# A change to a kernel

A Trainium2 kernel in Tile. Each change is traced through the code before it is run; then its result is given, and at the end why.

## The inputs

From the reference program:

~~~python
D_MODEL = 1024
BATCH = 1
SEQ = 256
DEPTH = 2
GRID_W = 64
CTX_LEN = 256
HEAD_DIM = 64
ATTN_BLOCK = 128
WINDOW = 128
ROPE_THETA = 10000.0
NORM_EPS = 1e-6
N_MOD = 9
N_BRANCHES = 3
D_FF = 2816
A_HEADS = 8
A_KV_HEADS = 2
B_HEADS = 8
B_KV_HEADS = 2
C_HEADS = 8
C_NOPE_DIM = 64
C_ROPE_DIM = 32
C_QK_DIM = C_NOPE_DIM + C_ROPE_DIM
C_V_DIM = 64
C_Q_RANK = 384
C_KV_RANK = 256
A_Q = A_HEADS * HEAD_DIM
A_KV = A_KV_HEADS * HEAD_DIM
B_Q = B_HEADS * HEAD_DIM
B_KV = B_KV_HEADS * HEAD_DIM
C_OUT = C_HEADS * C_V_DIM
KV_SPLITS = (A_KV, A_KV, B_KV, B_KV, C_KV_RANK, C_ROPE_DIM)
Q_SPLITS = (A_Q, B_Q, C_Q_RANK)
GATE_COLS = N_BRANCHES * D_MODEL
KV_COLS = sum(KV_SPLITS)
IN_COLS = KV_COLS + sum(Q_SPLITS) + GATE_COLS
kernel_name = "hybrid_gated_tri_attention_dit_block"
~~~

The reference program's inputs, by name, type and shape:

~~~text
x: float32 [1, 256, 1024]
c: float32 [1, 1024]
ctx: float32 [1, 256, 1024]
c_ctx: float32 [1024]
ada_w: float32 [2, 1024, 9216]
ada_b: float32 [2, 9216]
ffn1_norm: float32 [2, 1024]
ffn1_w_in: float32 [2, 1024, 5632]
ffn1_w_out: float32 [2, 2816, 1024]
mix_norm: float32 [2, 1024]
mix_w_in: float32 [2, 1024, 5280]
a_q_norm: float32 [2, 64]
a_k_norm: float32 [2, 64]
a_sink: float32 [2, 8]
b_q_norm: float32 [2, 64]
b_k_norm: float32 [2, 64]
c_q_lat_norm: float32 [2, 384]
c_w_uq: float32 [2, 384, 768]
c_kv_lat_norm: float32 [2, 256]
c_w_ukv: float32 [2, 256, 1024]
c_q_norm: float32 [2, 96]
c_k_norm: float32 [2, 96]
w_branch_a: float32 [2, 512, 1024]
w_branch_b: float32 [2, 512, 1024]
w_branch_c: float32 [2, 512, 1024]
mix_w_out: float32 [2, 1024, 1024]
ffn2_norm: float32 [2, 1024]
ffn2_w_in: float32 [2, 1024, 5632]
ffn2_w_out: float32 [2, 2816, 1024]
~~~

## The kernel

This version passes the check below. Parts that the changes do not touch are left out, as marked.

~~~python
from contextlib import ExitStack
import concourse.bass as bass
import concourse.tile as tile
from concourse import mybir
F32 = mybir.dt.float32
F32R = mybir.dt.float32r
AF = mybir.ActivationFunctionType
ALU = mybir.AluOpType
AX = mybir.AxisListType
PSUM = bass.MemoryType.PSUM
D = 1024
KD = 8
TX = 256
NT = 512
DEPTH = 2
# ... lines 16 to 19 left out
RW, WH, Q4 = 2, 8, 3
# ... lines 21 to 28 left out
HALF = (slice(0, 256), slice(256, 512))
G_AQ, G_AK, G_BQ, G_BK = 0, 128, 256, 384
G_CQ, G_CK = 512, 576
G_SINK = 640
# ... lines 33 to 40 left out
class Kernel:
# ... lines 42 to 53 left out
        self.first = None
        self.turns = -1
    def T(self, tag, shape, dt=F32, bufs=1):
        self.n += 1
        return self.sb.tile(shape, dt, name=f"{tag}_{self.n}", tag=tag, bufs=bufs)
    def P(self, tag, shape=(128, 512)):
        self.n += 1
        return self.ps.tile(list(shape), F32, name=f"p{tag}_{self.n}", tag=tag)
# ... lines 62 to 64 left out
    def small(self, tag, n):
        return self.T(tag, [128, n], bufs=4)
    def w(self, shape=(128, 512), dt=F32):
        return self.T("w", list(shape), dt, bufs=4)
    def pt(self, shape=(128, 512), dt=F32):
        return self.T("p", list(shape), dt, bufs=3)
# ... lines 71 to 76 left out
    def split(self, hi, lo, src, gain=None):
        if gain is None:
            self.nc.scalar.activation(out=hi, in_=src, func=AF.Copy)
            self.nc.vector.tensor_tensor(out=lo, in0=src, in1=hi.bitcast(F32), op=ALU.subtract)
        else:
            self.nc.scalar.activation(out=hi, in_=src, func=AF.Copy, scale=gain)
            self.nc.vector.scalar_tensor_tensor(
                out=lo, in0=src, scalar=gain, in1=hi.bitcast(F32), op0=ALU.mult, op1=ALU.subtract)
# ... lines 85 to 106 left out
    def fetch(self, name, at, n, part=512):
        nc = self.nc
        src = self.t[name][at]
        if name == "ffn_out":
            src = src.rearrange("p k m -> p (k m)")
        self.nchunk += 1
        if (self.start is not None or self.first) and self.nchunk % 2 == 0:
            raw = self.T("q4", [128, 1024], bufs=Q4)
            if self.start is not None:
                nc.gpsimd.tensor_copy(out=raw[0:1, 0:1], in_=self.start)
        else:
            raw = self.T("raw", [128, 1024], bufs=RW)
# ... lines 119 to 129 left out
        if self.late is None:
            nc.sync.dma_start(out=raw[:, :n], in_=src)
            for c in range(0, n, part):
                take(c)
        else:
            nc.sync.dma_start(out=raw[:, :512], in_=src[:, :512])
            take(0)
            self.late.append(second_half)
        return parts
    def block(self, parts, k):
        c = slice(k % 4 * 128, k % 4 * 128 + 128)
        return tuple(w[:, c] for w in parts[k // 4])
    def begin(self, ap):
        self.start = self.T("start", [1, 1], bufs=2)
        self.nc.gpsimd.tensor_copy(out=self.start, in_=ap.bitcast(F32))
    def setup(self):
# ... lines 146 to 150 left out
        nc.scalar.activation(out=self.cond[:, :, 0:2], in_=cin, func=AF.Silu)
        self.ident = cp.tile([128, 128], F32, name="ident")
        nc.sync.dma_start(out=self.ident, in_=t["ident"])
        self.identr = cp.tile([128, 128], F32R, name="identr")
        nc.vector.tensor_copy(out=self.identr, in_=self.ident)
# ... lines 156 to 166 left out
    def setup2(self, after):
        nc, t, cp = self.nc, self.t, self.cp
        mask = self.w((128, 256))
        nc.sync.dma_start(out=mask, in_=t["mask"])
        self.mask = cp.tile([128, 256], F32R, name="maskr")
        nc.vector.tensor_copy(out=self.mask, in_=mask)
        self.cs64 = cp.tile([128, 2, 2, 64], F32, name="cs64")
        nc.gpsimd.tensor_copy(out=self.cs64[0:1, 0, 0, 0:1], in_=after)
        nc.sync.dma_start(out=self.cs64, in_=t["cs64"])
        self.cs32 = cp.tile([128, 2, 2, 32], F32, name="cs32")
        nc.gpsimd.tensor_copy(out=self.cs32[0:1, 0, 0, 0:1], in_=after)
# ... lines 178 to 188 stand in the diff
        def load():
            n = len(raws)
            if n < len(todo):
                raw = self.T(("pth", "ptl")[n % 2], [128, D], bufs=2)
                nc.gpsimd.tensor_copy(out=raw[:, 0:1], in_=self.pace)
                nc.sync.dma_start(out=raw, in_=self.t["ada_t"][todo[n]])
                raws.append(raw)
        for _ in range(ADA_LOOK):
# ... lines 197 to 199 left out
        for l, m in mods:
            streams = 1 if l == DEPTH - 1 and m > 4 else 2
            o = self.mods[l][:, m]
            for j in range(KD):
                load()
                raw = raws[n]
                n += 1
                go = self.small("go", 1)
# ... lines 208 to 214 stand in the diff
            b = self.adab[:, l, m].unsqueeze(2).to_broadcast([128, KD, streams])
            nc.vector.tensor_tensor(out=o[:, :, :streams], in0=o[:, :, :streams], in1=b, op=ALU.add)
            self.set_gains(l, m, slice(0, KD), streams)
            yield
    def ada_product(self, acc, g, lhsT, rhs, first, last):
        g *= 32
        self.nc.tensor.matmul(acc[g:g + 32], lhsT=lhsT, rhs=rhs, start=first, stop=last, tile_position=(0, g))
    def ada_first(self, c, slots):
        acc = self.P("v", (128, 256))
        raws = []
        for k, raw in enumerate(slots):
            src = self.t["ada_w"][0, 0:2, k, :, c * 512:(c + 1) * 512]
            self.nc.sync.dma_start(out=raw.rearrange("p (m n) -> p m n", m=2), in_=src.rearrange("m p n -> p m n"))
        yield
        for k, raw in enumerate(slots):
            for g in range(4):
                self.ada_product(acc, g, self.cond[:, k], raw[:, g * 256:(g + 1) * 256], k == 0, k == KD - 1)
            yield
        yield from self.set_mods(acc, [(0, 0), (0, 1)], 4 * c, 2)
    def set_mods(self, acc, mods, k0, nj):
        nc = self.nc
        np_ = 64 * len(mods)
        ks = slice(k0, k0 + 2 * nj)
# ... lines 238 to 240 left out
        tr = self.P("v", (128, nj, 4, 32))
        for j in range(nj):
            nc.tensor.transpose(
                tr[:, j].rearrange("p g x -> p (g x)")[:, :np_], sb[:np_, j * 128:(j + 1) * 128], self.ident[:np_, :np_])
        for i, (l, m) in enumerate(mods):
            v = tr[:, :, 2 * i:2 * i + 2, 0:2].rearrange("p j g x -> p g j x")
            o = self.mods[l][:, m, ks]
            b = self.adab[:, l, m, ks].rearrange("p (c j) -> p c j", c=2).unsqueeze(3).to_broadcast([128, 2, nj, 2])
            nc.vector.tensor_tensor(out=o.rearrange("p (c j) x -> p c j x", c=2), in0=v, in1=b, op=ALU.add)
            self.set_gains(l, m, ks, 2)
        yield
    def set_gains(self, l, m, ks, streams):
        nc = self.nc
        o = self.mods[l][:, m, ks, :streams]
        n, which = divmod(m, 3)
        if which == 1:
            nc.vector.scalar_tensor_tensor(
                out=self.G[l][:, n, ks, :streams], in0=o, scalar=1.0,
                in1=self.gn[:, l, n, ks].unsqueeze(2).to_broadcast([128, ks.stop - ks.start, streams]),
                op0=ALU.add, op1=ALU.mult,
            )
        if which == 2:
            nc.vector.tensor_scalar(out=self.gate[l][:, n, ks, :streams], in0=o, scalar1=0.5, scalar2=None, op0=ALU.mult)
# ... lines 264 to 277 left out
    def sumsq(self, k, half):
        nc = self.nc
        src = self.x[k][:, HALF[half]]
# ... lines 281 to 289 left out
        self.hl = self.T("hl", [128, KD, NT], F32R)
    def norm(self, l, n, half, apply=True):
# ... lines 292 to 320 left out
        for _ in range(n):
            self.nc.tensor.matmul(out[:, :128], lhsT=self.ident, rhs=self.ident, start=True, stop=True)
    def modulate(self, l, n, half, k, R, v=None):
# ... lines 324 to 344 left out
    def add_x(self, l, n, d, half, acc, sq, old=None):
# ... lines 346 to 352 left out
    def col_product(self, wt, nk, rhs, acc, cols, ks=None):
# ... lines 354 to 357 left out
    def residual(self, l, n, weights, nk, rhs, halves, final, fill, after=None, old=None):
        self.need(l, 3 * n + 2)
        last = KD - 4 if final and len(halves) == 2 else KD
# ... lines 361 to 382 left out
        for half in halves if final else ():
# ... lines 384 to 405 left out
        for si, (t0, nt) in enumerate(SPLITS):
# ... lines 407 to 448 left out
    def tok_product(self, l, name, width, kc, raw, tts, tag=None):
# ... lines 450 to 452 left out
        for c in range(nch):
            nk = min(kc, KD - c * kc)
            chunks.append((c * kc, nk, self.chunk(name, (l, slice(None), slice(c * kc * width, (c * kc + nk) * width)), nk * width, width)))
        for p in range(0, len(tts), 2):
            pair = tts[p:p + 2]
# ... lines 458 to 473 left out
    def bc(self, ap, shape, axis):
        return ap.unsqueeze(axis).to_broadcast(shape)
    def rope_tables(self, l):
# ... lines 477 to 485 left out
        for c0, n, s in ((G_AQ, 128, 0.125), (G_BQ, 128, 0.125), (G_CQ, 64, 96.0 ** -0.5)):
# ... lines 487 to 489 left out
        for c0 in (G_CQ, G_CK):
            tb = self.T(f"tab{c0}", [128, 2, 2, 32])
            for cs in range(2):
                nc.gpsimd.tensor_tensor(
                    out=tb[:, :, cs], in0=self.cs32[:, :, cs],
                    in1=self.bc(g[:, c0 + 32 * cs:c0 + 32 + 32 * cs], [128, 2, 32], 1), op=ALU.mult)
            self.tab[c0] = tb
        self.nsink = self.T("nsink", [128, 8])
        nc.vector.tensor_scalar(out=self.nsink, in0=g[:, G_SINK:G_SINK + 8], scalar1=-1.0, scalar2=None, op0=ALU.mult)
    def rope_tables64(self, cols):
        g = self.gt
        for c0 in cols:
            tb = self.T(f"tab{c0 % 256}", [128, 2, 2, 64])
            for cs in range(2):
                self.nc.gpsimd.tensor_tensor(
                    out=tb[:, :, cs], in0=self.cs64[:, :, cs],
                    in1=self.bc(g[:, c0 + 64 * cs:c0 + 64 * cs + 64], [128, 2, 64], 1), op=ALU.mult)
            self.tab[c0] = tb
    def rope(self, t, tb, nh, nd, pool=False):
# ... lines 509 to 511 left out
        for a, b in ((0, hd), (hd, 0)):
            nc.gpsimd.tensor_tensor(
                out=sw[:, :, a:a + hd], in0=t[:, :, b:b + hd],
                in1=self.bc(tb[:, 1, a:a + hd], [128, nh, hd], 1), op=ALU.mult)
        eng = nc.gpsimd if pool else nc.vector
        eng.tensor_tensor(out=t, in0=t, in1=self.bc(tb[:, 0], [128, nh, nd], 1), op=ALU.mult)
        nc.vector.tensor_tensor(out=t, in0=t, in1=sw, op=ALU.add)
    def scale_heads(self, t, r, nh, nd):
        self.nc.vector.tensor_tensor(out=t, in0=t, in1=self.bc(r, [128, nh, nd], 2), op=ALU.mult)
    def gain_heads(self, t, c0, nh, nd):
        self.nc.vector.tensor_tensor(out=t, in0=t, in1=self.bc(self.gt[:, c0:c0 + nd], [128, nh, nd], 1), op=ALU.mult)
    def head_sumsq(self, t, nh, nd):
# ... lines 524 to 526 left out
        ss = self.small("ss", nh)
        nc.vector.tensor_reduce(out=ss, in_=sq, axis=AX.X, op=ALU.add)
        return ss
    def prep_heads(self, t, c0, tt, nh, rq=None):
        r = self.rsqrt_mean(self.head_sumsq(t, nh, 64), nh, 1.0 / 64, rq)
        if rq is None:
            self.scale_heads(t, r, nh, 64)
        if tt < 2:
            self.rope(t, self.tab[c0][:, tt], nh, 64, c0 == G_BQ)
# ... lines 536 to 545 stand in the diff
            self.rope_tables64((c0,))
# ... lines 547 to 665 stand in the diff
        self.at = 0
        for k in early:
            for f in preps[k]:
                f()
        lead()
        for i in range(min(depth, n)):
            fill()
            steps[i][0]()
        for j in range(n):
            self.at = j
# ... lines 676 to 680 left out
            steps[j][1]()
            if j + depth < n:
                steps[j + depth][0]()
            if j and steps[j - 1][2]:
                steps[j - 1][2]()
        self.at = n
        fill()
        if steps[-1][2]:
            steps[-1][2]()
    def up_product(self, lat, wts, nk, width, raw, tts):
        nc = self.nc
        for i, tt in enumerate(tts):
            acc = self.P("ds"[i % 2], (128, width))
            tk = slice(tt * 128, (tt + 1) * 128)
            for k in range(nk):
                hi, lo = wts[k]
                self.mm3(acc, (lat[0][k][:, tk], lat[1][k][:, tk]), (hi, lo), k == 0, k == nk - 1)
            if i % 2:
                nc.vector.tensor_copy(out=raw[:, tt], in_=acc)
            else:
                nc.scalar.activation(out=raw[:, tt], in_=acc, func=AF.Copy)
    def c_head(self, raw, h, tts, tag, out, gain=None):
        nc = self.nc
        cols = slice(0, len(tts) * 128)
        tr = self.P(tag)
        for tt in tts:
            nc.tensor.transpose(tr[:96, tt * 128:(tt + 1) * 128], raw[:, tt, h, 0:96], self.ident)
        self.split(out[0][:96, cols], out[1][:96, cols], tr[:96, cols], gain=gain)
    def latent_norm(self, l, raw, nd, c0, tts):
        nc = self.nc
        gain = self.pt((128, nd))
        nc.sync.dma_start(out=gain, in_=self.t["gains"][l, :, c0:c0 + nd])
        for tt in tts:
            src = raw[tt][:, :nd]
# ... lines 715 to 719 left out
    def latent_heads(self, raw, nd, tts, dst, between):
        cols = slice(0, len(tts) * 128)
        for k in range(nd // 128):
            tr = self.P("t")
            for tt in tts:
                self.nc.tensor.transpose(tr[:, tt * 128:(tt + 1) * 128], raw[tt][:, k * 128:(k + 1) * 128], self.ident)
            self.split(dst[0][k][:, cols], dst[1][k][:, cols], tr[:, cols])
            between()
    def rope_key(self, ckv):
# ... lines 729 to 731 left out
        for tt in range(4):
            kr = ckv[tt][:, 256:288]
            sq = self.w((128, 32))
            nc.scalar.activation(out=sq, in_=kr, func=AF.Square, accum_out=skr[:, tt:tt + 1])
# ... lines 736 to 740 left out
        nc.vector.tensor_scalar(out=skr, in0=skr, scalar1=1.0 / 96, scalar2=EPS, op0=ALU.mult, op1=ALU.add)
        return krg, skr
    def c_queries(self, l, qT, q, hf, qtts):
        wq = []
        for k0, nk in ((0, 2), (2, 1)):
            wq += self.chunk("w_uq", (l, hf, slice(None), slice(k0 * 384, (k0 + nk) * 384)), nk * 384, 384)
        self.up_product(qT, wq, 3, 384, q[:, :, 4 * hf:4 * hf + 4].rearrange("p t h d -> p t (h d)"), qtts)
    def c_keys(self, l, kvT, kv, hf):
        self.up_product(kvT, self.chunk("w_ukv", (l, hf), 1024), 2, 512,
                        kv.rearrange("p t h d -> p t (h d)"), range(4))
    def prep_c_keys(self, kv, skr, rk):
        nc = self.nc
        for tt in range(4):
            nope = kv[:, tt, :, 0:64]
            ss = self.head_sumsq(nope, 4, 64)
            v = self.small("v", 4)
            nc.vector.tensor_scalar(out=v, in0=ss, scalar1=1.0 / 96, scalar2=skr[:, tt:tt + 1], op0=ALU.mult, op1=ALU.add)
            self.scale_heads(nope, self.pow(v, 4, rk[:, tt]), 4, 64)
    def prep_c_queries(self, q, hf, qtts):
        for tt in qtts:
            src = q[:, tt]
            self.rsqrt_mean(self.head_sumsq(src, 4, 96), 4, 1.0 / 96, self.rq[2][:, tt, 4 * hf:4 * hf + 4])
            if tt < 2:
                self.rope(src[:, :, 64:96], self.tab[G_CQ][:, tt], 4, 32)
            else:
                self.gain_heads(src[:, :, 64:96], G_CQ, 4, 32)
    def mla(self, kvs, q, krg, rk, yc, qtts, halves, steps, preps, depth, done):
        nc = self.nc
        both = len(halves) == 2
        for h in range(8):
            hf, i = divmod(h, 4)
# ... lines 772 to 779 stand in the diff
            def prep(hf=hf, i=i, h=h, got=got):
                def pair():
                    c = self.T("q4", [128, 2, NT], F32R, bufs=Q4)
                    return [c[:, j] for j in range(2)]
                got["k"] = pair()
                got["q"] = pair() if both else [v[:, h, HALF[1]] for v in (self.hh, self.hl)]
                self.last_k = got["k"][0]
                self.c_head(kvs[hf], i, range(4), "t", got["k"])
                self.c_head(q, h, qtts, "v", got["q"], self.gc[:96, 2:3])
            n = len(steps)
            per = 3 if both else 2
            at = min(n - 2 * per + 1, n - depth - 1)
# ... lines 792 to 805 stand in the diff
            self.col_product(wt, nk, rhs, acc, cols, (k, k + 1))
            yield (cols.stop - cols.start) * 3 / 2400
    def gate_tanh(self, l, b, d, whole, out):
        g = self.P("d")
        yield from self.col_fill(self.chunk("w_gate", (l, d, b), 1024), KD, self.h_rhs(), g, whole)
        self.nc.scalar.activation(out=out, in_=g[:, whole], func=AF.Tanh, scale=0.5)
    def merge(self, l, b, y, m, whole, ready=lambda: True, ths=None, out=None):
        nc, t = self.nc, self.t
        for d in range(KD):
            if b == 0:
                th = m[d][:, whole]
            elif ths:
                th = ths[d][:, whole]
            else:
                th = self.T("th", [128, NT])[:, whole]
                yield from self.gate_tanh(l, b, d, whole, th)
# ... lines 822 to 824 left out
            p = self.P("d")
            yield from self.col_fill(self.chunk("w_br", (l, d, b), 512), 4, yr, p, whole)
            nc.vector.scalar_tensor_tensor(out=th, in0=th, scalar=1.0, in1=p[:, whole], op0=ALU.add, op1=ALU.mult)
            if b == 1:
                nc.gpsimd.tensor_tensor(out=m[d][:, whole], in0=m[d][:, whole], in1=th, op=ALU.add)
            if b == 2:
                nc.vector.tensor_tensor(out=th, in0=m[d][:, whole], in1=th, op=ALU.add)
                self.split(out[0][d][:, whole], out[1][d][:, whole], th)
# ... lines 833 to 842 left out
    def mixer(self, l, last, after):
        nc, t = self.nc, self.t
        self.start = None
        halves = (0,) if last else (0, 1)
        qtts = (0, 1) if last else (0, 1, 2, 3)
        whole = slice(0, 256 * len(halves))
        nh = 256 * len(halves)
        scale = len(halves)
        def drain(gen):
            for _ in gen:
# ... lines 853 to 855 left out
        self.rq = [self.T(f"rq{b}", [128, 4, 8]) for b in range(3)]
        g3 = self.raw4(512)
        gen = self.tok_product(l, "w_kv", 512, 2, g3, (0, 1, 2, 3))
        for i, _ in enumerate(gen):
# ... lines 860 to 868 left out
        aq = self.T("m3", [128, 4, 512])
        aq = [aq[:, tt] for tt in range(4)]
        drain(self.tok_product(l, "w_aq", 512, 2, aq, qtts))
        for tt in qtts:
# ... lines 873 to 877 left out
        bq, ckv, cq = [], [], []
        steps, preps = [], {}
        for half in halves:
            self.gqa(0, aq, G_AQ, half, y[0], steps, preps, depth)
        na = len(steps)
        def branch_b():
            y[1] += [self.T(f"m{i}", [128, 4, NT], F32R) for i in (3, 4)]
        preps[na - depth, 0] = [branch_b]
        for half in halves:
            self.gqa(1, bq, G_BQ, half, y[1], steps, preps, depth)
        ready, have, ths = [], [], []
        def fill():
            def gates(ds):
                for d in ds:
                    m.append(self.T(f"x{d}", [128, NT]))
# ... lines 893 to 896 left out
            self.K[1] = self.k_heads(g3, 1)
            self.rope_tables64((G_BQ,))
            bq.extend(self.raw4(512))
            yield from self.tok_product(l, "w_bq", 512, 2, bq, qtts, "d")
            left = list(qtts)
            for i, us in enumerate(gates(range(4, KD))):
                if left and i % 3 == 0:
                    tt = left.pop(0)
                    self.prep_heads(bq[tt].rearrange("p (h d) -> p h d", h=8), G_BQ, tt, 8, self.rq[1][:, tt])
                yield us
            early = []
            if last:
                early += [v[:, HALF[1]] for v in m]
                for d in range(KD):
                    yield from self.gate_tanh(l, 1, d, whole, early[d])
            yield from self.merge(l, 0, y[0], m, whole, lambda: self.at > na)
            c = self.T("m0", [128, 4, 384])
            cq.extend(c[:, tt] for tt in range(4))
            yield from self.tok_product(l, "w_cq", 384, 2, cq, qtts, "d")
            self.latent_norm(l, cq, 384, G_CQL, qtts)
            have.append(True)
            c = self.T("m1", [128, 4, 288])
            ckv.extend(c[:, tt] for tt in range(4))
            yield from self.tok_product(l, "w_ckv", 288, 3, ckv, (0, 1, 2, 3), "d")
            self.latent_norm(l, ckv, 256, G_CKVL, range(4))
            have.append(True)
            yield from self.merge(l, 1, y[1], m, whole, lambda: ready, early)
            for i in (3, 4):
                c = self.T(f"m{i}", [128, 4, NT])
                ths.extend(c[:, j] for j in range(4))
            for d in range(KD):
                yield from self.gate_tanh(l, 2, d, whole, ths[d][:, whole])
# ... lines 929 to 934 stand in the diff
        self.attention(steps, preps, lambda: fill(us["a"] if self.at < na else us["b"]), depth, lambda: fill(us["q"]))
        t3 = [self.T("q4", [128, 2, NT], F32R, bufs=Q4) for _ in range(3)]
        qT = [[t3[s][:, 0], t3[s][:, 1], t3[2][:, s]] for s in range(2)]
        while not have:
            fill(1.0)
        self.latent_heads(cq, 384, qtts, qT, lambda: fill(us["latent"]))
        while len(have) < 2:
# ... lines 942 to 949 stand in the diff
        self.c_queries(l, qT, q, 0, qtts)
        self.latent_heads(ckv, 256, range(4), kvT, lambda: fill(us["latent"]))
        fill(us["ups"])
        for hf in range(2):
            if hf:
                self.c_queries(l, qT, q, hf, qtts)
            kvs.append(self.T(f"m{hf}", [128, 4, 4, 128]))
            self.c_keys(l, kvT, kvs[hf], hf)
            self.prep_c_queries(q[:, :, 4 * hf:4 * hf + 4], hf, qtts)
# ... lines 959 to 974 stand in the diff
        self.begin(self.last_k[0:1, 0:1])
        fill(1e3)
        old = []
        for d in range(0, KD, 2):
            c = self.T(("pth", "ptl")[d // 2 % 2], [128, 2, NT], bufs=2)
            for j in range(2):
# ... lines 981 to 987 stand in the diff
            pass
        nc.scalar.activation(out=self.small("go", 1), in_=out[0][KD - 1][:, 0:1].bitcast(F32), func=AF.Silu)
        self.x = []
        def weights(d):
            self.x.append(self.T(f"x{d}", [128, NT]))
            return self.chunk("w_out", (l, d), 1024)
        self.residual(l, 1, weights, KD, out, halves, True, lambda n: None, after, old)
    def run(self):
        nc = self.nc
        self.setup()
        self.done = set()
# ... lines 999 to 1006 stand in the diff
        self.new_h()
        self.first, self.late = True, []
        self.ahead(4)
        first = self.ada_first(0, slots[0])
        next(first)
        rest = self.ada_first(1, slots[1])
        next(rest)
        late = [second_half(slots[1][4][0:1, 0:1]) for second_half in self.late]
        self.late = None
        norms = [self.norm(0, 0, half, False) for half in range(2)]
        xn = [self.T(tag, [128, NT], bufs=1 if tag == "th" else 3) for tag in ("vh", "vh", "vh", "th", "p", "p", "p")]
        xn = [v[:, h] for v in xn for h in HALF]
        xn = [xn[:KD], xn[KD:]]
        for half in (0, 1, 0, 1):
            next(first)
            R = next(norms[half])
            for v, x in zip(xn[half] if R else (), self.x):
                nc.vector.tensor_tensor(out=v, in0=x[:, HALF[half]], in1=R, op=ALU.mult)
        for _ in first:
# ... lines 1026 to 1029 left out
        def products(accs, rhs):
            self.begin(slots[1][-1][0:1, 0:1])
            for take in late:
                take()
            at = [1, 2, 3, 4, 5, 6, 7, 8, 8, 10]
            for n in range(KD * len(accs)):
                k, (acc, wt) = n // len(accs), accs[n % len(accs)]
                self.col_product(wt, KD, rhs, acc, slice(0, NT), (k, k + 1))
                while at and at[0] == n + 1:
                    at.pop(0)
                    next(rest)
                    if not at:
                        for kk in range(KD // 2, KD):
                            modulate(kk)
            self.setup2(slots[1][-1][0:1, 0:1])
        for k in range(KD // 2):
            modulate(k)
        self.first = products
# ... lines 1048 to 1053 left out
        def ffn(l, f, halves, after):
            self.steps = self.ada(pend[l, f]) if pend[l, f] else iter(())
            gap = PACE[l, f]
            done = [0]
            def fill(blocks):
                done[0] += blocks
                while done[0] >= gap > 0:
                    done[0] -= gap
                    next(self.steps, None)
            self.ffn(l, f, halves, fill, after)
            for _ in self.steps:
                pass
        for l in range(DEPTH):
            last = l == DEPTH - 1
            def then_norm(ll, n):
                def after(half):
# ... lines 1070 to 1072 left out
                    self.pending.append([0, self.norm(ll, n, half), ticks])
                return after
            ffn(l, 0, (0, 1), then_norm(l, 1))
            self.mixer(l, last, then_norm(l, 2))
            if last:
# ... lines 1078 to 1082 left out
def _layout(inputs):
    import numpy as np
    f = {k: np.asarray(v) for k, v in inputs.items()}
    f32 = np.float32
    o = {}
    o["x"] = np.concatenate([f["x"][0], f["ctx"][0]], 0).T.reshape(KD, 128, NT)
    o["cond"] = np.stack([f["c"][0], f["c_ctx"]], -1).reshape(KD, 128, 2).transpose(1, 0, 2)
    o["ada_w"] = f["ada_w"][:1].reshape(1, KD, 128, 9, D).transpose(0, 3, 1, 2, 4)[:, :2]
    o["ada_t"] = f["ada_w"].reshape(DEPTH, D, 9, KD, 128).transpose(0, 2, 3, 4, 1)
    o["condb"] = np.repeat(np.stack([f["c"][0], f["c_ctx"]])[None], 128, axis=0)
    o["ada_b"] = f["ada_b"].reshape(DEPTH, 9, KD, 128).transpose(3, 0, 1, 2)
    o["gnorm"] = np.stack([f["ffn1_norm"], f["mix_norm"], f["ffn2_norm"]], 1).reshape(DEPTH, 3, KD, 128).transpose(3, 0, 1, 2)
    w_in = np.stack([f["ffn1_w_in"], f["ffn2_w_in"]]).reshape(2, DEPTH, KD, 128, 2, NFF, 128)
    o["ffn_in"] = w_in.transpose(0, 1, 5, 4, 3, 2, 6).reshape(2, DEPTH, NFF, 2, 128, 1024)
    w_out = np.stack([f["ffn1_w_out"], f["ffn2_w_out"]]).reshape(2, DEPTH, NFF, 128, KD, 128)
    o["ffn_out"] = w_out.transpose(0, 1, 4, 3, 2, 5)
# ... lines 1099 to 1110 stand in the diff
    for n, c in cols.items():
        o[n] = mw[:, :, c].reshape(DEPTH, KD, 128, len(c)).transpose(0, 2, 1, 3).reshape(DEPTH, 128, KD * len(c))
    gw = mw[:, :, cq + 384:].reshape(DEPTH, KD, 128, 3, KD, 128)
    o["w_gate"] = gw.transpose(0, 4, 3, 2, 1, 5).reshape(DEPTH, KD, 3, 128, 1024)
    br = np.stack([f["w_branch_a"], f["w_branch_b"], f["w_branch_c"]], 1).reshape(DEPTH, 3, 2, 4, 64, KD, 128)
    o["w_br"] = br.transpose(0, 5, 1, 2, 4, 3, 6).reshape(DEPTH, KD, 3, 128, 512)
    wo = f["mix_w_out"].reshape(DEPTH, KD, 128, KD, 128)
    o["w_out"] = wo.transpose(0, 3, 2, 1, 4).reshape(DEPTH, KD, 128, 1024)
    p96 = np.concatenate([np.arange(64), 64 + p32])
    uq = f["c_w_uq"].reshape(DEPTH, 3, 128, 2, 4, 96)[..., p96]
    o["w_uq"] = uq.transpose(0, 3, 2, 1, 4, 5).reshape(DEPTH, 2, 128, 3 * 384)
    ukv = f["c_w_ukv"].reshape(DEPTH, 2, 128, 2, 512)
    o["w_ukv"] = ukv.transpose(0, 3, 2, 1, 4).reshape(DEPTH, 2, 128, 1024)
    row = []
    for n in ("a_q_norm", "a_k_norm", "b_q_norm", "b_k_norm"):
        g = f[n][:, p64]
        row += [g, np.roll(g, 32, axis=1)]
# ... lines 1128 to 1134 stand in the diff
    col = ([aq, aq], [bq, bq], [f["c_q_norm"][:, :64], one], [f["c_k_norm"][:, :64], one])
    o["gcol"] = np.stack([np.concatenate(c, 1) for c in col], -1)
    o["ident"] = np.eye(128, dtype=f32)
    q, k = np.arange(128)[:, None], np.arange(128)[None, :]
    o["mask"] = np.concatenate([np.where(k <= q, 0, NEG), np.where(k >= q, 0, NEG)], 1).astype(f32)
    for n, dim in (("cs64", 64), ("cs32", 32)):
        nf = dim // 4
        inv = f32(10000.0) ** (-np.arange(nf, dtype=f32) / f32(nf))
        tok = np.arange(TX)
        rr, cc = (tok // 64).astype(f32), (tok % 64).astype(f32)
        ang = np.concatenate([rr[:, None] * inv, cc[:, None] * inv], 1).astype(f32)
        c, s = np.cos(ang).astype(f32), np.sin(ang).astype(f32)
        tb = np.stack([np.concatenate([c, c], 1), np.concatenate([-s, s], 1)], 1)
        o[n] = tb.reshape(2, 128, 2, dim).transpose(1, 0, 2, 3)
    return {k: np.ascontiguousarray(v) for k, v in o.items()}
def body(tc, t, out):
    with ExitStack() as ctx:
        ctx.enter_context(tc.manual_schedule(engines={mybir.EngineType.PE}))
        first = Kernel(ctx, Nothing(), Nothing(), Nothing())
        first.run()
        Kernel(ctx, tc, t, out, first.used).run()
def kernel(**inputs):
    import numpy as np
# ... lines 1158 to 1167 left out
    return np.ascontiguousarray(y.reshape(D, TX).T)[None]
~~~

## The check

Each version is built for the chip and then run in the instruction-level simulator with its race detector on. The run must end, and the outputs must be finite and agree with the reference within bounds. A version can fail by a data race, a semaphore race, a deadlock, NaN or inf, wrong values, a read of memory that it has not written, or a refusal by the build. The simulator fills memory that was never written with NaN and refuses most reads of bytes that still belong to an earlier tile. Tile gives a tile its slot at its first write; tiles of one tag take their slots in the order in which the code first writes them, while other ready work may be reordered; a deadlock over slots is found when the kernel is built.

## Change 1, to the kernel above

~~~diff
--- before.py
+++ after.py
@@ -178,11 +178,11 @@
         nc.sync.dma_start(out=self.cs32, in_=t["cs32"])
     def ada(self, mods):
         nc = self.nc
-        cb = self.T("m5", [128, 2, D])
-        for i in range(2):
-            nc.gpsimd.tensor_copy(out=cb[:, i, 0:1], in_=self.pace)
-        nc.sync.dma_start(out=cb, in_=self.t["condb"])
-        nc.scalar.activation(out=cb, in_=cb, func=AF.Silu)
+        cb = [self.T("m5", [128, D], bufs=2) for _ in range(2)]
+        for i, c in enumerate(cb):
+            nc.gpsimd.tensor_copy(out=c[:, 0:1], in_=self.pace)
+            nc.sync.dma_start(out=c, in_=self.t["condb"][:, i])
+            nc.scalar.activation(out=c, in_=c, func=AF.Silu)
         junk = self.T("m6", [128, 2, D])
         todo = [(l, m, j) for l, m in mods for j in range(KD)]
         raws = []
@@ -208,7 +208,7 @@
                 nc.gpsimd.tensor_scalar(out=go, in0=self.pace, scalar1=1.0, scalar2=1.0, op0=ALU.min, op1=ALU.max)
                 for i in range(streams):
                     nc.vector.scalar_tensor_tensor(
-                        out=junk[:, i], in0=raw, scalar=go, in1=cb[:, i], op0=ALU.mult, op1=ALU.mult,
+                        out=junk[:, i], in0=raw, scalar=go, in1=cb[i], op0=ALU.mult, op1=ALU.mult,
                         accum_out=o[:, j, i:i + 1])
                 if j < KD - 1:
                     yield
@@ -536,10 +536,10 @@
         elif rq is None:
             self.gain_heads(t, c0, nh, 64)
     def prep_v(self, raw):
-        V = self.V = self.T("m6", [128, 4, 4, 128], F32R)
+        self.V = self.T("m6", [128, 4, 4, 64])
         for tt in range(4):
             v = raw[tt][:, 256:512].rearrange("p (h d) -> p h d", h=4)
-            self.split(V[:, tt, :, 0:64], V[:, tt, :, 64:128], v)
+            self.nc.scalar.activation(out=self.V[:, tt], in_=v, func=AF.Copy)
     def prep_k(self, raw, b):
         c0 = (G_AK, G_BK)[b]
         if b:
@@ -547,119 +547,158 @@
         for tt in range(4):
             self.prep_heads(raw[tt][:, b * 128:(b + 1) * 128].rearrange("p (h d) -> p h d", h=2), c0, tt, 2)
     def k_heads(self, raw, b):
-        nc = self.nc
-        K = self.T(f"m{4 + b}", [128, 2, 2, NT], F32R)
+        K = self.T("m4", [128, 2, NT], F32R) if b == 0 else self.kb
         tr = self.P("t")
         for tt in range(4):
-            nc.tensor.transpose(tr[:, tt * 128:(tt + 1) * 128], raw[tt][:, b * 128:(b + 1) * 128], self.ident)
-        for kv in range(2):
-            src = tr[kv * 64:kv * 64 + 64]
-            at = slice(kv * 64, kv * 64 + 64)
-            for o in (kv, 1 - kv):
-                nc.scalar.activation(out=K[o * 64:o * 64 + 64, 0, kv], in_=src, func=AF.Copy)
-            for o in range(2):
-                nc.vector.tensor_tensor(out=K[o * 64:o * 64 + 64, 1, kv], in0=src, in1=K[at, 0, kv].bitcast(F32), op=ALU.subtract)
+            self.nc.tensor.transpose(tr[:, tt * 128:(tt + 1) * 128], raw[tt][:, b * 128:(b + 1) * 128], self.ident)
+        self.split(K[:, 0], K[:, 1], tr)
         return K
     def q_heads(self, raw, c0, half, g):
-        nc = self.nc
         tr = self.P("t")
         for p in range(2):
             for j in range(2):
-                c = (4 * g + 2 * p) * 64
-                nc.tensor.transpose(tr[:, (2 * p + j) * 128:(2 * p + j + 1) * 128], raw[2 * half + j][:, c:c + 128], self.ident)
+                c = (2 * g + p) * 128
+                self.nc.tensor.transpose(
+                    tr[:, (2 * p + j) * 128:(2 * p + j + 1) * 128], raw[2 * half + j][:, c:c + 128], self.ident)
         q = self.T("q4", [128, 2, 2, 256], F32R, bufs=Q4)
-        for e in range(2):
-            a, o = slice(64 * e, 64 * e + 64), slice(64 - 64 * e, 128 - 64 * e)
-            src = tr[a].rearrange("p (h q) -> p h q", h=2)
-            self.split(q[a, :, e], q[o, :, e], src, gain=self.gc[a, c0 // 256:c0 // 256 + 1] if half else None)
+        self.split(q[:, 0], q[:, 1], tr.rearrange("p (h q) -> p h q", h=2),
+                   gain=self.gc[:, c0 // 256:c0 // 256 + 1] if half else None)
         return q
-    def attend(self, b, head, half, lhs, rhs, V, y, done=None):
-        nc = self.nc
-        sink = head if b == 0 else None
-        mask = b == 0 and half == 0
+    def exps(self, n, p, s, r, nm, den):
+        for i in range(n):
+            self.nc.scalar.activation(
+                out=p[:, i], in_=s[:, i], func=AF.Exp, scale=r[:, i:i + 1], bias=nm[:, i:i + 1], accum_out=den[:, i:i + 1])
+    def transposed(self, PT, p, qts, nk):
+        w = 128 * len(qts)
+        tr = self.P("t", (128, nk, w))
+        for i in range(len(qts)):
+            for kt in range(nk):
+                self.nc.tensor.transpose(tr[:, kt, i * 128:(i + 1) * 128], p[:, i, kt * 128:(kt + 1) * 128], self.ident)
+        self.nc.scalar.activation(out=PT, in_=tr, func=AF.Copy)
+    def values(self, outs, V, PT, nk):
+        for kt in range(nk):
+            for e, o in enumerate(outs):
+                self.nc.tensor.matmul(o, lhsT=V(e, kt + 4 - nk), rhs=PT(e, kt), start=(kt == 0), stop=(kt == nk - 1), tile_position=(0, 64 * e))
+    def attend_pair(self, b, pair, half, q, K, V, y):
+        nc = self.nc
+        ks = slice(0, 512) if half == 0 else slice(256, 512)
+        nk = 4 if half == 0 else 2
+        at = slice(2 * pair, 2 * pair + 2)
+        p, PT, out = {}, {}, []
+        def first(qts):
+            n, w = len(qts), 512 // len(qts)
+            s = [self.P("s", (128, n, w)) for _ in range(2)]
+            for i, qt in enumerate(qts):
+                for a, c in ((0, 0), (0, 1), (1, 0)):
+                    for e in range(2):
+                        nc.tensor.matmul(
+                            s[e][:, i], lhsT=q(e, qt)[a], rhs=K(e)[c][:, ks], start=(a + c == 0),
+                            stop=(a == 1 and not (b == 0 and half == 0)), tile_position=(64 * e, 0))
+            if b == 0 and half == 0:
+                qt = qts[0]
+                c = slice(128, 256) if qt == 0 else slice(0, 128)
+                for e in range(2):
+                    nc.tensor.matmul(s[e][:, 0, c], lhsT=self.identr, rhs=self.mask[:, qt * 128:(qt + 1) * 128], start=False, stop=True)
+            self.npair += 1
+            if self.npair % 2:
+                places = [self.ring[:, e] for e in range(2)]
+            else:
+                places = [self.pt() for _ in range(2)]
+            p[qts] = [v.rearrange("p (n w) -> p n w", n=n) for v in places]
+            r = self.rq[b][:, 2 * half + qts[0]:2 * half + qts[0] + n, at].rearrange("p n e -> p e n")
+            nm = self.small("nm", 2 * n).rearrange("p (e n) -> p e n", e=2)
+            den = self.small("den", 2 * n).rearrange("p (e n) -> p e n", e=2)
+            for e in range(2):
+                nc.vector.tensor_reduce(out=nm[:, e], in_=s[e], axis=AX.X, op=ALU.max, negate=True)
+            nc.vector.tensor_tensor(out=nm, in0=nm, in1=r, op=ALU.mult)
+            if b == 0:
+                nc.vector.tensor_tensor(out=nm, in0=nm, in1=self.bc(self.nsink[:, at], [128, 2, n], 2), op=ALU.min)
+            for e in range(2):
+                self.exps(n, p[qts][e], s[e], r[:, e], nm[:, e], den[:, e])
+            if b == 0:
+                es = self.small("es", 2 * n).rearrange("p (e n) -> p e n", e=2)
+                for e in range(2):
+                    sink = G_SINK + 2 * pair + e
+                    nc.scalar.activation(out=es[:, e], in_=nm[:, e], func=AF.Exp, bias=self.gt[:, sink:sink + 1])
+                nc.vector.tensor_tensor(out=den, in0=den, in1=es, op=ALU.add)
+            rd = self.small("rd", 2 * n).rearrange("p (e n) -> p e n", e=2)
+            nc.vector.reciprocal(out=rd, in_=den)
+            for e in range(2):
+                for i in range(n):
+                    nc.gpsimd.tensor_scalar(out=p[qts][e][:, i], in0=p[qts][e][:, i], scalar1=rd[:, e, i:i + 1], scalar2=1.0, op0=ALU.mult, op1=ALU.mult)
+        def second(qts, e):
+            if e == 0:
+                PT[qts] = self.T("pth", [128, 2, nk, 512 // nk], bufs=2)
+            self.transposed(PT[qts][:, e], p[qts][e], qts, nk)
+        def third(qts):
+            if qts[0] == 0:
+                out.append(self.P("v", (128, 256)))
+            o = out[0]
+            c = slice(qts[0] * 128, (qts[-1] + 1) * 128)
+            self.values([o[64 * e:64 * e + 64, c] for e in range(2)], V, lambda e, kt: PT[qts][:, e, kt], nk)
+            if qts[-1] == 1:
+                self.split(*y(), o)
+        steps = []
+        for qts in ((0,), (1,)) if half == 0 else ((0, 1),):
+            steps.append((lambda qts=qts: first(qts), lambda qts=qts: second(qts, 0), None))
+            steps.append((lambda: None, lambda qts=qts: second(qts, 1), lambda qts=qts: third(qts)))
+        return steps
+    def attend(self, head, half, q, K, V, y, done=None):
+        nc = self.nc
         ks = slice(0, 512) if half == 0 else slice(256, 512)
         nk = 4 if half == 0 else 2
         PT, p = [], {}
-        def scores(s, qt):
-            ops = lhs(qt)
-            for i, (a, b) in enumerate(zip(ops, rhs())):
-                nc.tensor.matmul(s, lhsT=a, rhs=b[:, ks], start=(i == 0), stop=(i == len(ops) - 1 and not mask))
-            if mask:
-                c = slice(128, 256) if qt == 0 else slice(0, 128)
-                nc.tensor.matmul(s[:, c], lhsT=self.identr, rhs=self.mask[:, qt * 128:(qt + 1) * 128], start=False, stop=True)
-        def softmax(s, p, r, n):
-            nm = self.small("nm", n)
-            nc.vector.tensor_reduce(out=nm, in_=s, axis=AX.X, op=ALU.max, negate=True)
-            low = None if sink is None else self.nsink[:, sink:sink + 1]
-            if n == 1 and sink is not None:
-                nc.vector.tensor_scalar(out=nm, in0=nm, scalar1=r, scalar2=low, op0=ALU.mult, op1=ALU.min)
-            else:
-                nc.vector.tensor_tensor(out=nm, in0=nm, in1=r, op=ALU.mult)
-                if sink is not None:
-                    nc.vector.tensor_scalar(out=nm, in0=nm, scalar1=low, scalar2=None, op0=ALU.min)
-            den = self.small("den", n)
-            for i in range(n):
-                nc.scalar.activation(
-                    out=p[:, i], in_=s[:, i], func=AF.Exp, scale=r[:, i:i + 1], bias=nm[:, i:i + 1], accum_out=den[:, i:i + 1])
-            if sink is not None:
-                es = self.small("es", n)
-                nc.scalar.activation(out=es, in_=nm, func=AF.Exp, bias=self.gt[:, G_SINK + sink:G_SINK + sink + 1])
-                nc.vector.tensor_tensor(out=den, in0=den, in1=es, op=ALU.add)
-            rd = self.small("rd", n)
-            nc.vector.reciprocal(out=rd, in_=den)
-            for i in range(n):
-                nc.gpsimd.tensor_scalar(out=p[:, i], in0=p[:, i], scalar1=rd[:, i:i + 1], scalar2=1.0, op0=ALU.mult, op1=ALU.mult)
         def first(qts):
             n, w = len(qts), 512 // len(qts)
             s = self.P("s", (128, n, w))
             for i, qt in enumerate(qts):
-                scores(s[:, i], qt)
+                for a, c in ((0, 0), (0, 1), (1, 0)):
+                    nc.tensor.matmul(s[:, i], lhsT=q(qt)[a], rhs=K()[c][:, ks], start=(a + c == 0), stop=(a == 1))
             p[qts] = self.pt((128, n, w))
-            t0 = 2 * half + qts[0]
-            softmax(s, p[qts], self.rq[b][:, t0:t0 + n, head], n)
+            r = self.rq[2][:, 2 * half + qts[0]:2 * half + qts[0] + n, head]
+            nm = self.small("nm", n)
+            nc.vector.tensor_reduce(out=nm, in_=s, axis=AX.X, op=ALU.max, negate=True)
+            nc.vector.tensor_tensor(out=nm, in0=nm, in1=r, op=ALU.mult)
+            den = self.small("den", n)
+            self.exps(n, p[qts], s, r, nm, den)
+            rd = self.small("rd", n)
+            nc.vector.reciprocal(out=rd, in_=den)
+            for i in range(n):
+                nc.gpsimd.tensor_scalar(out=p[qts][:, i], in0=p[qts][:, i], scalar1=rd[:, i:i + 1], scalar2=1.0, op0=ALU.mult, op1=ALU.mult)
         def second(qts):
             if not PT:
-                PT.extend(self.T(tag, [128, nk, 256], F32R, bufs=2) for tag in ("pth", "ptl"))
-            w = 128 * len(qts)
-            tr = self.P("t", (128, nk, w))
-            for i in range(len(qts)):
-                for kt in range(nk):
-                    nc.tensor.transpose(tr[:, kt, i * 128:(i + 1) * 128], p[qts][:, i, kt * 128:(kt + 1) * 128], self.ident)
-            q = slice(qts[0] * 128, qts[0] * 128 + w)
-            self.split(PT[0][:, :, q], PT[1][:, :, q], tr)
+                PT.append(self.T("pth", [128, nk, 256], bufs=2))
+            c = slice(qts[0] * 128, (qts[-1] + 1) * 128)
+            self.transposed(PT[0][:, :, c], p[qts], qts, nk)
         def third():
-            o = self.P("v", (128, 256))
-            for kt in range(nk):
-                v = V(kt + 4 - nk)
-                nc.tensor.matmul(o, lhsT=v, rhs=PT[0][:, kt], start=(kt == 0), stop=False)
-                nc.tensor.matmul(o, lhsT=v, rhs=PT[1][:, kt], start=False, stop=(kt == nk - 1))
+            o = self.P("v", (128, 128))
+            outs = [o[64 * e:64 * e + 64] for e in range(2)]
+            self.values(outs, lambda e, kt: V(kt), lambda e, kt: PT[0][:, kt, e * 128:(e + 1) * 128], nk)
             dst = y()
-            if len(dst) == 1:
-                tmp = self.T("yt", [64, 256], bufs=2)
-                nc.scalar.activation(out=tmp, in_=o[64:128], func=AF.Copy)
-                nc.vector.tensor_tensor(out=dst[0], in0=o[0:64], in1=tmp, op=ALU.add)
-            else:
-                p0 = dst[0].start_partition()
-                rest = self.T("yt", [128, 256], bufs=2)[p0:p0 + 64]
-                nc.scalar.activation(out=dst[0], in_=o[0:64], func=AF.Copy)
-                nc.vector.tensor_tensor(out=rest, in0=o[0:64], in1=dst[0].bitcast(F32), op=ALU.subtract)
-                nc.vector.tensor_tensor(out=dst[1], in0=o[64:128], in1=rest, op=ALU.add)
+            for e, v in enumerate(outs):
+                c = slice(e * 128, (e + 1) * 128)
+                if len(dst) == 1:
+                    nc.scalar.activation(out=dst[0][:, c], in_=v, func=AF.Copy)
+                else:
+                    self.split(dst[0][:, c], dst[1][:, c], v)
             if done:
                 done()
         groups = ((0,), (1,)) if half == 0 else ((0, 1),)
-        return [(lambda q=q: first(q), lambda q=q: second(q), third if q is groups[-1] else None) for q in groups]
+        return [(lambda g=g: first(g), lambda g=g: second(g), third if g is groups[-1] else None) for g in groups]
+    def block_of(self, v, i):
+        return v[i] if isinstance(v, list) else v[:, i]
     def gqa(self, b, raw, c0, half, y, steps, preps, depth):
         for g in range(2):
             q = []
             preps.setdefault((len(steps) - depth - 2, 0), []).append(lambda q=q, g=g: q.append(self.q_heads(raw, c0, half, g)))
-            for i in range(4):
-                steps += self.attend(
-                    b, 4 * g + i, half,
-                    lambda qt, q=q, i=i: [q[0][:, i // 2, i % 2, qt * 128:(qt + 1) * 128]] * 2,
-                    lambda g=g: (self.K[b][:, 0, g], self.K[b][:, 1, g]),
-                    lambda kt, g=g: self.V[:, kt, 2 * b + g],
-                    lambda g=g, i=i: [v[g * 64:g * 64 + 64, i, HALF[half]] for v in y],
-                )
+            for i in range(2):
+                def queries(e, qt, q=q, i=i):
+                    return [q[0][64 * e:64 * e + 64, s, i, qt * 128:(qt + 1) * 128] for s in range(2)]
+                steps += self.attend_pair(
+                    b, 2 * g + i, half, queries,
+                    lambda e: [self.K[b][64 * e:64 * e + 64, s] for s in range(2)],
+                    lambda e, kt: self.V[:, kt, 2 * b + e],
+                    lambda g=g, i=i: [v[:, 2 * g + i, HALF[half]] for v in y])
     def attention(self, steps, preps, fill, depth, lead=lambda: None):
         n = len(steps)
         early = sorted(k for k in preps if k[0] < 0)
@@ -772,8 +811,8 @@
             got = {}
             def prep_v(hf=hf, i=i, got=got):
                 th = not both and i == 3
-                V = got["V"] = self.T("th" if th else "vh", [128, 4, 128], F32R, bufs=1 if th else 3)
-                self.split(V[:, :, 0:64], V[:, :, 64:128], kvs[hf][:, :, i, 64:128])
+                V = got["V"] = self.T("th" if th else "vh", [128, 4, 64], bufs=1 if th else 3)
+                nc.scalar.activation(out=V, in_=kvs[hf][:, :, i, 64:128], func=AF.Copy)
             def prep_k(hf=hf, i=i):
                 nc.vector.tensor_tensor(
                     out=kvs[hf][:, :, i, 64:96], in0=krg, in1=self.bc(rk[:, hf, :, i], [128, 4, 32], 2), op=ALU.mult)
@@ -792,14 +831,13 @@
             preps.setdefault((at, 0), []).extend([prep_v, prep_k])
             preps.setdefault((n - depth - 1, 1), []).append(prep)
             for half in halves:
-                def lhs(qt, half=half, got=got):
+                def queries(qt, half=half, got=got):
                     c = slice(256 * half + qt * 128, 256 * half + (qt + 1) * 128)
-                    q = got["q"]
-                    return [q[0][:96, c], q[0][:96, c], q[1][:96, c]]
+                    return [v[:96, c] for v in got["q"]]
                 last = both and half and hf and i
-                steps += self.attend(2, h, half, lhs, lambda got=got: [got["k"][j][:96] for j in (0, 1, 0)],
+                steps += self.attend(h, half, queries, lambda got=got: [v[:96] for v in got["k"]],
                                      lambda kt, got=got: got["V"][:, kt],
-                                     lambda hf=hf, i=i, half=half: [v[64 * hf:64 * hf + 64, i, HALF[half]] for v in yc],
+                                     lambda hf=hf, i=i, half=half: [self.block_of(v, i)[64 * hf:64 * hf + 64, HALF[half]] for v in yc],
                                      done=(lambda i=i: done(i)) if last else None)
     def col_fill(self, wt, nk, rhs, acc, cols):
         for k in range(nk):
@@ -929,6 +967,8 @@
         us = FILLS[l]
         fill = self.filler(fill())
         self.K = [None, None]
+        self.npair = 0
+        self.kb, self.ring = (self.T("m5", [128, 2, NT], dt, bufs=2) for dt in (F32R, F32))
         fill(us["keys"])
         self.K[0] = self.k_heads(g3, 0)
         fill(us["start"] - us["keys"])
@@ -942,8 +982,8 @@
             fill(5.0)
         ready.append(True)
         krg, skr = self.rope_key(ckv)
-        kvT = self.T("m5", [128, 2, 2, NT], F32R)
-        kvT = [[kvT[:, s, k] for k in range(2)] for s in range(2)]
+        kvT = [self.T("m5", [128, 2, NT], F32R, bufs=2) for _ in range(2)]
+        kvT = [[v[:, k] for k in range(2)] for v in kvT]
         rk = self.T("rk", [128, 2, 4, 4])
         q = self.T("m6", [128, 4, 8, 96])
         kvs = []
@@ -959,16 +999,16 @@
             self.prep_c_keys(kvs[hf], skr, rk[:, hf])
         fill(us["c0"])
         if last:
-            yc = self.T("m5", [128, 4, NT], F32R)
-            hl = yc = [yc[:, :, h] for h in HALF]
+            hl = yc = [self.T("m5", [128, 4, 256], F32R, bufs=2) for _ in range(2)]
         else:
-            yc = [self.T("m5", [128, 4, NT])]
+            c = [self.T("m5", [128, 2, NT], bufs=2) for _ in range(2)]
+            yc = [[c[i // 2][:, i % 2] for i in range(4)]]
             hl = []
         def done(i):
             if not hl:
                 hl.extend(self.T(f"m{j}", [128, 4, NT], F32R) for j in (0, 1))
-                self.split(hl[0][:, 0], hl[1][:, 0], yc[0][:, 0])
-            self.split(hl[0][:, i], hl[1][:, i], yc[0][:, i])
+                self.split(hl[0][:, 0], hl[1][:, 0], yc[0][0])
+            self.split(hl[0][:, i], hl[1][:, i], yc[0][i])
         steps, preps = [], {}
         self.mla(kvs, q, krg, rk, yc, qtts, halves, steps, preps, DEPTH_C[l], done)
         self.attention(steps, preps, lambda: fill(us["c"]), DEPTH_C[l])
@@ -981,7 +1021,8 @@
                 nc.sync.dma_start(out=c[:, j, :nh], in_=xd[d + j][:, :nh])
                 old.append(c[:, j])
         out = [[self.T("vh", [128, NT], F32R, bufs=3) for _ in range(3)] + [self.T("th", [128, NT], F32R)], []]
-        for v, tag, n, bufs in ((out[0], "m0" if last else "m5", 4, 1), (out[1], "m6", 6, 1), (out[1], "q4", 2, Q4)):
+        firsts = ((out[0], "m0", 4, 1),) if last else ((out[0], "m5", 2, 2), (out[0], "m5", 2, 2))
+        for v, tag, n, bufs in (*firsts, (out[1], "m6", 6, 1), (out[1], "q4", 2, Q4)):
             c = self.T(tag, [128, n, NT], F32R, bufs=bufs)
             v += [c[:, j] for j in range(n)]
         for _ in self.merge(l, 2, hl, m, whole, ths=ths, out=out):
@@ -999,8 +1040,11 @@
         self.load_x()
         slots = []
         for i in (6, 5, 4, 3, 1, 0):
-            c = self.T(f"m{i}", [128, 2, 1024])
-            slots += [c[:, j] for j in range(2)]
+            if i == 5:
+                slots += [self.T("m5", [128, 1024], bufs=2) for _ in range(2)]
+            else:
+                c = self.T(f"m{i}", [128, 2, 1024])
+                slots += [c[:, j] for j in range(2)]
         for tag in ("pth", "ptl"):
             slots += [self.T(tag, [128, 1024], bufs=2) for _ in range(2)]
         slots = slots[:KD], slots[KD:]
@@ -1099,12 +1143,14 @@
     p64 = np.concatenate([np.arange(0, 64, 2), np.arange(1, 64, 2)])
     p32 = np.concatenate([np.arange(0, 32, 2), np.arange(1, 32, 2)])
     heads = lambda n: np.concatenate([h * 64 + p64 for h in range(n)])
+    pairs = [0, 4, 1, 5, 2, 6, 3, 7]
+    queries = np.concatenate([h * 64 + p64 for h in pairs])
     mw = f["mix_w_in"]
     ak, av, bk, bv, ckv, ckr, aq, bq, cq = np.cumsum([0, 128, 128, 128, 128, 256, 32, 512, 512])
     cols = {
         "w_kv": np.concatenate([ak + heads(2), bk + heads(2), av + np.arange(128), bv + np.arange(128)]),
-        "w_aq": aq + heads(8),
-        "w_bq": bq + heads(8),
+        "w_aq": aq + queries,
+        "w_bq": bq + queries,
         "w_ckv": np.concatenate([ckv + np.arange(256), ckr + p32]),
         "w_cq": cq + np.arange(384),
     }
@@ -1128,7 +1174,7 @@
     for n in ("c_q_norm", "c_k_norm"):
         g = f[n][:, p96]
         row += [g[:, 64:], np.roll(g[:, 64:], 16, axis=1)]
-    row += [f["a_sink"], f["c_q_lat_norm"], f["c_kv_lat_norm"]]
+    row += [f["a_sink"][:, pairs], f["c_q_lat_norm"], f["c_kv_lat_norm"]]
     o["gains"] = np.repeat(np.concatenate(row, 1)[:, None, :], 128, axis=1)
     one = np.ones((DEPTH, 64), f32)
     aq, bq = f["a_q_norm"][:, p64], f["b_q_norm"][:, p64]
~~~

### Trace

1. The hunks in order:
   - `ada`: `cb` goes from one `m5` tile [128,2,1024] to two of [128,1024], bufs=2; the product reads `cb[i]`.
   - `prep_v`: `self.V` becomes [128,4,4,64] F32 under `m6`.
   - `k_heads`: K is [128,2,512] F32R, from `m4` or `self.kb`. `q_heads` splits all 128 partitions at once.
   - `attend_pair` (new): two `s` tiles, p in `self.ring` or two `p` tiles, one `pth`, one `v`.
   - `attend`: one `pth` in F32, output [128,128] in two column tiles.
   - `gqa`: two pairs per g. `mla`: V is [128,4,64], and y goes through `block_of`.
   - `mixer`: `kb`, `ring`, `kvT`, `yc` and `out[0]` become pairs in `m5`.
   - `run`: slots of `m5` split. `_layout`: query columns and sinks permuted by `pairs`.

2. `ada`. `condb` is laid out as [128,2,1024], so `[:, i]` is [128,1024], the shape of `c`. Each tile is 4 KiB, and two match the old 8 KiB. Each tile is stamped, loaded and activated before the product reads it. This closes.

3. Head order. Slots hold heads 0,4,1,5,2,6,3,7. `q_heads` with g=1, p=0 takes `c = 256`: slots 4 and 5, heads 2 and 6. After the transpose, partitions 0-63 hold head 2 and 64-127 head 6. K has kv head 0 on 0-63 and kv head 1 on 64-127. Head 2 belongs to kv 0 and head 6 to kv 1, which is right. V uses `2 * b + e`, matching `av` then `bv` in `w_kv`. Output goes to block `2 * g + i` = 2: head 2 on partitions 0-63, head 6 above. `w_br` is reshaped (2,4,64), so head 4a+b sits at partition 64a, block b. The layouts agree.

4. Sinks and row scales. `rq` is computed per column slot, so index `2*pair + e` follows the permutation. `f["a_sink"][:, pairs]` permutes the sinks alike, and `nsink` comes from the same row. For n=1, `r` is [128,2,1], `nm` [128,2,1], and `bc(nsink[:, at], ..., 2)` is [128,2,1]. For n=2 all are [128,2,2]. exp(nm + sink) is added to den. The arithmetic is the old one.

5. Score matmuls. Operands at `64*e : 64*e+64` go with `tile_position=(64 * e, 0)`, so row tile equals start partition. Could two row tiles meet in one bank? The Trainium skill's PSUM page warns that different row tiles writing one bank × quadrant collide. Here e=0 writes `s[0]` and e=1 writes `s[1]`, separate [128,512] F32 tiles of one full bank each. The mask matmul contracts 128 rows, overlaps both row tiles in the array, and follows the products in program order. No two disjoint row tiles share a bank.

6. Accumulation flags. The terms are (0,0), (0,1), (1,0): start on the first, stop on the last unless a mask follows. With half 1, i=1 starts a group in the bank where i=0 is already complete, so clearing bits costs nothing. All three products hi·hi, hi·lo, lo·hi are present.

7. Value matmuls. `outs` are partitions 0-63 and 64-127 of one `v` bank, at `tile_position=(0, 64*e)`. Do the interleaved groups clear each other? The clear covers only the written quadrants: 0-1 for e=0, 2-3 for e=1. Different column tiles may use one bank. Operands are F32 V [128,64] and F32 PT [128,w], both K=128. For half 0, the start of qt=1 clears bits over columns 0-127, but that group had ended and its data stays. `split` reads after qt=1. This closes.

8. Indices of V: `kt + 4 - nk` gives 0..3 for half 0, and 2,3 for half 1, where `ks` is keys 256-511. Correct in both callers.

9. `ring` by hand. `npair` 1 uses ring, 2 uses two `p` tiles, 3 ring. Pair m has its first at step 2m. Depth's value is left out for the mixer. In the old code one `p` tile per step with bufs=3 makes a depth of at most three likely: at depth 4 the code would write a fourth tile before `steps[0][1]` reads the first, and that write would have to wait for it. At depth 3: firsts 0,1,2 fill ring and `p`; j=0 transposes e=0; j=1 transposes e=1 and then issues `steps[4][0]`, which rewrites ring. Both reads precede it. At depth 2, step 4 is issued at j=2, also later. Tile orders the overwrite after the reads.

10. Other slots. `pth`: pair m is allocated at step 2m, its third runs at j=2m+2 after the next pair's allocation, so two are live with bufs=2. The `p` tag: a pair holds two of three, leaving one for `latent_norm`'s gain, which finishes with its own generator stretch. `s` needs two slots at once. `P` passes no bufs and shows four tags t, v, s, d; two each fill eight banks, but the pool line is left out. Small tags have four slots, and each of them takes one tile per pair first.

11. Could `v` stay open harmfully? `out[0]` spans thirds two steps apart. The printed fills in the mixer use `d`, and `t` in `k_heads`, not `v`; `c_head`'s `v` belongs to the MLA steps only. A second slot would cover another user too. No printed cycle.

12. `m5` order. The mixer has `kb` and `ring`, then `kvT` twice, `yc` twice, and `out[0]` twice when not last. `ring` may be written before `kb`, yet both slots are free after the ffn's `ada` generator is exhausted. `kvT` is first written in `latent_heads(ckv...)`, after the A/B attention returned. `yc` follows `c_keys` for hf=1, the last reader of `kvT`. `out[0]` follows the last `done`, which read `yc`. Sizes are all 4 KiB: 2·512·4, 1024·4, 4·256·4. No holder waits on a later one.

13. Step counts. Half 0: two pairs × four steps = 8 per g, the old 4 heads × 2. Half 1: two × two = 4, as before. So `na`, the preps keys and `self.at > na` keep their meaning: the third of step na-1 runs at j = na. The empty first of odd steps removes work only.

14. MLA output. `o[64*e:...]` holds query block e; `dst[:, c]` takes columns e·128. With two dsts, `split` subtracts SBUF hi from PSUM source: only one input is SBUF, so the quadrant hang rule does not apply. Non-last `yc[0]` is a list of four [128,512]; last `yc` tiles give `v[:, i]` [128,256] with `HALF[0]`. `done` indexes `yc[0][i]`. `out[0]` has 4+2+2 entries, or 4+4 when last.

15. `run`: six tags still give 12 slots plus 4, and the m5 tiles are [128,1024] like the views. Dry run: `isinstance(v, list)` is false for a placeholder tile and indexing follows. No failure there.

16. No fault was found. The riskiest new access is the reuse of `ring` behind the look-ahead, closed by the second e=1 transposes coming in `steps[j][1]()` before `steps[j + depth][0]()` for depth up to 3. The residual risks are the unseen PSUM slot count and any unseen `m5` user. The forecast is a pass.

Verdict before the run: it passes the check (chance of passing: 77 in 100).

### Result

The version passed the check.

## Why change 1 passed

A near version read memory that it had not written, or went out of bounds:

~~~text
RuntimeError: Attempt to read data for sbuf tensor pth_917_4413 (id: 834) accessed memory that's potentially conflicting with
  - pth_606_3028 (line 58, 
~~~

From that version to this one (the hunks that bear on the fault; 3 others are left out):

~~~diff
--- before.py
+++ after.py
@@ -585,5 +585,5 @@
         nk = 4 if half == 0 else 2
         at = slice(2 * pair, 2 * pair + 2)
-        state = {}
+        p, PT, out = {}, {}, []
         def first(qts):
             n, w = len(qts), 512 // len(qts)
@@ -626,15 +626,15 @@
             for e in range(2):
                 for i in range(n):
-                    nc.gpsimd.tensor_scalar(out=p[e][:, i], in0=p[e][:, i], scalar1=rd[:, e, i:i + 1], scalar2=1.0, op0=ALU.mult, op1=ALU.mult)
+                    nc.gpsimd.tensor_scalar(out=p[qts][e][:, i], in0=p[qts][e][:, i], scalar1=rd[:, e, i:i + 1], scalar2=1.0, op0=ALU.mult, op1=ALU.mult)
         def second(qts, e):
             if e == 0:
-                state["PT"] = self.T("pth", [128, 2, nk, 512 // nk], bufs=2)
-            self.transposed(state["PT"][:, e], state[qts][e], qts, nk)
+                PT[qts] = self.T("pth", [128, 2, nk, 512 // nk], bufs=2)
+            self.transposed(PT[qts][:, e], p[qts][e], qts, nk)
         def third(qts):
             if qts[0] == 0:
-                state["o"] = self.P("v", (128, 256))
-            o, PT = state["o"], state["PT"]
+                out.append(self.P("v", (128, 256)))
+            o = out[0]
             c = slice(qts[0] * 128, (qts[-1] + 1) * 128)
-            self.values([o[64 * e:64 * e + 64, c] for e in range(2)], V, lambda e, kt: PT[:, e, kt], nk)
+            self.values([o[64 * e:64 * e + 64, c] for e in range(2)], V, lambda e, kt: PT[qts][:, e, kt], nk)
             if qts[-1] == 1:
                 self.split(*y(), o)
~~~

The easiest place to break is the hand-over from `second` to `third`. In `attention`, `steps[j][1]()` runs before `steps[j - 1][2]()`. For half 0 a pair has four steps, counted from its own first. `third((0,))` belongs to step 1, so it runs at step 2, just after `second((1,), 0)` has made a new `pth` tile. The passing code writes `PT[qts] = self.T("pth", ...)` and reads `PT[qts][:, e, kt]`, so `third((0,))` still gets its own tile, in which both heads are written. Two `pth` tiles are then live, which `bufs=2` allows.

The near version kept one key. `state["PT"]` already named the tile of `(1,)` when `third((0,))` took `o, PT = state["o"], state["PT"]`. Only `[:, 0]` of that tile had been written; `[:, 1]` comes with `second((1,), 1)` one step later. The e=1 value matmul therefore read bytes last owned by an older `pth` tile.

The message fits: a read of `pth_917_4413` conflicts with `pth_606_3028`, two tiles of one tag. The part of it printed here does not name the reading instruction; the e=1 matmul is the one that the code order points to. The deciding order comes from the code; the refusal of such a read is the checker's rule. On a chip (not run) the matmul would be expected to use stale or wrong probabilities.

The trace in hindsight. The forecast was right. Step 10 comes closest to the cause: it counts that the earlier pair's third runs "after the next pair's allocation" and checks the two slots. It never asks which tile the late `third` names, and never quotes the key in `PT[qts]` that keeps it on its own. Step 16 ranks the reuse of `ring` as riskiest; that check holds up to depth 3, but the near run points to `PT`. The pass settles for the simulator the doubts left open on PSUM slots, the unprinted depth and unseen `m5` users. Steps 9, 10 and 12 leaned on left-out lines for these. It settles nothing about row tiles or PSUM banks on the chip.

To carry over. When a pipelined attention step is split so that its last stage runs after the next group's middle stage, check that each tile handed over is kept under its own group's key, as well as that the tag has slots for both groups.
